# A change to a kernel

A Trainium2 kernel in Tile. Each change is traced through the code before it is run; then its result is given, and at the end why.

## The inputs

From the reference program:

~~~python
D_MODEL = 1024
BATCH = 1
SEQ = 512
DEPTH = 1
HG_HEADS = 4
HG_DK = 128
HG_DV = 128
HG_WIDTH = HG_HEADS * HG_DK
HG_CHUNK = 64
DA_HEADS = 4
DA_HEAD = 64
DA_VDIM = 2 * DA_HEAD
DA_QK_WIDTH = DA_HEADS * 2 * DA_HEAD
DA_WIDTH = DA_HEADS * DA_VDIM
Q_BLOCK = 128
ROPE_THETA = 10000.0
N_GROUPS = 4
EXPERTS_PER_GROUP = 8
N_EXPERTS = N_GROUPS * EXPERTS_PER_GROUP
TOP_K = 2
D_FF_EXPERT = 512
MOE_BLOCK = 128
EPS = 1e-6
IN_COLS = 4 * HG_WIDTH + 2 * DA_QK_WIDTH + DA_WIDTH + 2 * D_MODEL
N_MEM = 256
RMS_EPS = 1e-6
RW_HEADS = 8
RW_HEAD_DIM = 64
RW_WIDTH = RW_HEADS * RW_HEAD_DIM
RW_DECAY_LORA = 64
RW_AAA_LORA = 64
RW_GATE_LORA = 128
RW_GN_EPS = 64e-5
DSA_HEADS = 8
DSA_HEAD_DIM = 64
DSA_WIDTH = DSA_HEADS * DSA_HEAD_DIM
DSA_KV_RANK = 128
IDX_HEADS = 4
IDX_DIM = 64
IDX_TOPK_MAX = 256
X_HEADS = 4
X_HEAD_DIM = 256
X_WIDTH = X_HEADS * X_HEAD_DIM
N_EXPERTS_2 = N_GROUPS * EXPERTS_PER_GROUP
TOP_K_INNER = 2
D_EXPERT = 512
MOE_BLOCK_2 = 256
RW_COLS = sum(RW_SIZES)
def setup_inputs(seed=0):
    out = dict(first_inputs(seed))
    for name, value in second_inputs(seed + 1).items():
        if name != "x":
            out[name + "_2"] = value
    return out
def setup_inputs(seed=0):
    import zlib
    import numpy as np
    out = dict(_drawn_inputs(seed))
    spreads = {}
    factors = {'rw_w2_2': 5.525,
     'rw_a0_2': 3.102,
     'rw_k_k_2': 4.039,
     'rw_k_a_2': 3.235,
     'rw_ln_w_2': 3.67,
     'rw_ln_b_2': 5.35,
     'kv_norm_2': 5.374,
     'b_gate_2': 8.0,
     'norm_cross_2': 6.153,
     'norm_mem_2': 7.185,
     'b_router_g_2': 50.6,
     'b_router_e_2': 31.152,
     'norm_final_2': 7.755,
     'norm_ffn_2': 8.0}
    for name, (base, spread) in spreads.items():
        noise = np.random.default_rng([zlib.crc32(name.encode()), seed]).standard_normal(out[name].shape)
        drawn = base * np.exp(spread * noise) if base else spread * noise
        out[name] = jnp.asarray(drawn.astype(out[name].dtype))
    for name, factor in factors.items():
        out[name] = (out[name] * factor).astype(out[name].dtype)
    return out
~~~

## The kernel

This version passes the check below. Parts that the changes do not touch are left out, as marked.

~~~python
from contextlib import ExitStack
import itertools
import math
import numpy as np
import concourse.bass as bass
import concourse.tile as tile
from concourse import mybir
import concourse._compat as _compat
def _quiet(msg, *args, **kwargs):
    pass
_compat.warn_once_per_call_stack = _quiet
_compat.log.warn_once_per_call_stack = _quiet
# ... lines 13 to 26 left out
D = 1024
# ... lines 28 to 55 left out
        self.parts, self.at, self.n = [], {}, 0
    def add(self, name, a):
        self.at[name] = (self.n, a.shape[1])
# ... lines 59 to 62 left out
def prep(inp):
    g = {k: np.asarray(v) for k, v in inp.items()}
    A = {}
    A["x"] = np.ascontiguousarray(g["x"].reshape(4, 128, D))
# ... lines 67 to 89 left out
    ck = np.concatenate([w[:, 2688:2756], np.zeros((D, 60), np.float32), w[:, 2304:2432]], axis=1)
# ... lines 91 to 109 left out
    A["mem"] = np.ascontiguousarray(g["mem_2"].reshape(2, 128, D))
# ... lines 111 to 140 left out
class Net:
    def __init__(self, tc, ins, out, at, dump=None):
        self.tc, self.nc, self.I, self.out, self.at = tc, tc.nc, ins, out, at
        self.dump = dump or {}
        self.es = ExitStack()
        self.pinned, self.late, self.moe_pool = False, None, None
        self.todo, self.ready, self.cur, self.rest, self.bufs = [], [], [], [], {}
# ... lines 148 to 151 left out
    def split(self, hi, lo, src, scale=None, lo_eng=None):
# ... lines 153 to 159 left out
    def pin(self, i):
        if self.pinned:
            self.tc.keep_in_program_order(i)
    def mm(self, *a, **k):
        self.pin(self.nc.tensor.matmul(*a, **k))
# ... lines 165 to 169 left out
    def persistent(self):
        tc, nc, es = self.tc, self.nc, self.es
        self.P = es.enter_context(tc.tile_pool(name="persist", bufs=1))
        self.ps = es.enter_context(tc.tile_pool(name="ps", bufs=1, space=PSUM))
        P = self.P
        self.acc = P.tile([128, 4, D], F32, name="acc")
# ... lines 176 to 198 left out
        return self.ps.tile(list(shape), dt, name="ps_" + tag, tag=tag, bufs=bufs)
    def banks(self, *tags):
        self.bset, self.nbank = tags, -1
    def _norm_tile(self, x, out, wk, junk):
# ... lines 203 to 205 left out
        nc.scalar.activation(ss[:, 1:2], ss[:, 0:1], AF.Sqrt, scale=1.0 / D, bias=self.eps)
# ... lines 207 to 213 left out
    def half_square(self, t, i, junk, vector=False):
        self._square(vector, junk, self.acc[:, t, i * 512:(i + 1) * 512], self.nq[:, i, t:t + 1])
    def sqrt_table(self):
        self.tc.keep_in_program_order(self.nc.scalar.activation(self.nq[:, 2, 0:1], self.eps, AF.Sqrt))
    def row_scale(self):
        nc, nq = self.nc, self.nq
        with self.tc.high_priority():
            nc.vector.tensor_add(nq[:, 2, :], nq[:, 0, :], nq[:, 1, :])
            nc.scalar.activation(nq[:, 2, :], nq[:, 2, :], AF.Sqrt, scale=1.0 / D, bias=self.eps)
            nc.vector.reciprocal(self.r, nq[:, 2, :])
    def _norm4(self, outs):
        with self.tc.high_priority():
            for t in range(4):
                r = self.r[:, t:t + 1]
                if t == 1:
                    self.nc.scalar.activation(outs[t], self.acc[:, t, :], AF.Copy, scale=r)
                else:
                    self.nc.vector.tensor_scalar(outs[t], self.acc[:, t, :], r, None, op0=ALU.mult)
    def _norm_tp(self, xs, gain, hi, lo):
# ... lines 233 to 238 left out
        for k, b in enumerate(banks):
            nc.scalar.activation(hi[:, k, :w], b[:, :w], AF.Copy, scale=gain[:, k:k + 1])
            nc.vector.scalar_tensor_tensor(lo[:, k, :w], b[:, :w], gain[:, k:k + 1], hi[:, k, :w].bitcast(F32),
                                           op0=ALU.mult, op1=ALU.subtract)
    def tok_sums(self, b, sq, c, ind):
        g = ind.shape[1]
        for t in range(4):
            self.nc.tensor.matmul(b[:, t, c:c + g], sq[:, t * 128:(t + 1) * 128], ind, start=True, stop=True)
# ... lines 247 to 258 left out
    def wslot(self, src, pool, tag="wslot", n=None):
        k = src.shape[1] // 512
        t = pool.tile([128, k, 512], F32, name="wslot", tag=tag, bufs=self.bufs.get((pool, tag)))
# ... lines 262 to 270 left out
    def ahead(self, n):
        while self.todo and len(self.ready) < n:
            pool, tag = next(self.where)
            pool = {"late": self.late, "moe": self.moe_pool}.get(pool, pool)
            src, c = self.todo.pop(0)
            self.ready.append(self.wslot(src, pool, tag, c))
# ... lines 277 to 325 left out
    def dense1(self, rings, late):
        tc, nc, I = self.tc, self.nc, self.I
# ... lines 328 to 332 left out
        self.plan(halves(I["wd1"], 0, 27), [], [(es.enter_context(tc.tile_pool(name="ring1", bufs=2)), "wslot")])
# ... lines 334 to 338 left out
        xin = big("C", (128, 4, D))
# ... lines 340 to 352 left out
        with tc.high_priority():
            for t in range(4):
                self._norm_tile(xin[:, t, :], xin[:, t, :], wk, junk=self.acc[:, t, :])
        self._norm_tp([xin[:, t, :] for t in range(4)], col("norm_mix"), hT[0], hT[1])
        raw = self.acc
# ... lines 358 to 361 left out
        mn = big("D", (128, 2, D))
# ... lines 363 to 377 left out
        for k in range(8):
# ... lines 379 to 381 left out
            nc.scalar.activation(mT[:, k, :], b, AF.Copy, scale=self.nmem[:, k:k + 1])
# ... lines 383 to 419 left out
        for t in range(4):
            sq = k4([128, 1024])
            nc.gpsimd.tensor_mul(sq, raw[:, t, :], raw[:, t, :])
            nc.vector.reduce_sum(ss[:, t], sq.rearrange("p (i h d) -> p i h d", i=2, h=8), axis=AX.X)
        nc.scalar.activation(ss, ss, AF.Sqrt, scale=1.0 / 64, bias=self.eps)
# ... lines 425 to 445 left out
        def scales(r):
            nc.scalar.activation(r, r, AF.Sqrt, scale=1.0 / 128, bias=self.eps)
            nc.vector.reciprocal(r, r)
        rd = A.tile([128, 4, 8], F32, name="onr", bufs=2)
        for h in range(4):
            vh = dv[:, :, h * 128:(h + 1) * 128]
            aT = B.tile([128, 4, 512], F32, name="aT", bufs=2)
            for i in range(4):
# ... lines 454 to 459 left out
                for m, b in enumerate(sb):
# ... lines 461 to 464 left out
                    nc.scalar.activation(pe[:, :n], b[:, :n], AF.Exp, scale=0.125, bias=st[:, 2 + m:3 + m],
# ... lines 466 to 479 left out
            sq = k4([128, 512])
            nc.scalar.activation(sq, b, AF.Square)
            b = self.bank("a", (128, 4, 2))
            self.tok_sums(b, sq, 0, one2)
# ... lines 484 to 493 left out
        th = big("D")
        dense(8, hT, "T", lambda j, b: nc.scalar.activation(th[:, j, :], b, AF.Tanh, scale=0.5))
# ... lines 496 to 510 left out
        av = self.acc.rearrange("p t n -> p (t n)")
# ... lines 512 to 515 left out
        for h in range(4):
# ... lines 517 to 525 left out
            nc.scalar.activation(dr, dr, AF.Exp, scale=-1.0)
            nc.gpsimd.tensor_mul(krel[:, h, :], kk[:, h, :], dr)
            nc.scalar.activation(de, de, AF.Exp, scale=-1.0)
# ... lines 529 to 540 left out
        for m in range(4):
# ... lines 542 to 577 left out
            sq = k2([128, 4, 128])
            nc.scalar.activation(sq, bo, AF.Square)
            b = self.bank("a", (128, 8))
            for h in range(4):
                nc.tensor.matmul(b[:, 2 * h:2 * h + 2], sq[:, h, :], one2, start=True, stop=True)
# ... lines 583 to 586 left out
        def gate(i):
            gt[i] = big("gt%d" % i)
            dense(8, hT, "T", lambda j, b: nc.scalar.activation(gt[i][:, j, :], b, AF.Tanh, scale=0.5))
        for i in range(4):
            gate(i)
        yh = [big("D", dt=F32R), big("E", dt=F32R)]
        og = B.tile([128, 4, 512], F32, name="aT", bufs=2)
        def ev_og(j, b):
            s = og[:, j, :]
            nc.scalar.activation(s, b, AF.Tanh, scale=0.5)
# ... lines 597 to 611 left out
        for i in range(2):
            def ev_hg(j, b, i=i):
# ... lines 614 to 617 left out
                nc.scalar.activation(mx[0][:, c, :], t, AF.Copy, scale=0.5)
# ... lines 619 to 621 left out
        for t in range(4):
            nc.scalar.dma_start(self.acc[:, t, :], I["x"][t])
# ... lines 624 to 626 left out
        late()
        m32 = self.late.tile([128, 8, 256], F32, name="m32", tag="xg")
        nc.scalar.dma_start(m32, self.memd)
        self.mem = [self.late.tile([128, 2, 4, 256], F32R, name="ms", tag="wslot", bufs=3) for _ in range(2)]
        for i in range(2):
            def ev_o(j, b, i=i):
                a = self.acc[:, j, i * 512:(i + 1) * 512]
# ... lines 634 to 657 left out
    def keys_values(self):
        nc = self.nc
        self.kvd = self.dram.tile([2, 2, 128, 4, 256], F32, name="kvd")
        t = self.late.tile([128, 4, 512], F32R, name="kvo", tag="xg")
# ... lines 662 to 689 left out
    def route_half(self, i, tmp, fill=None):
# ... lines 691 to 695 left out
        if i:
            xl = self.late.tile([128, 4, 512], F32, name="xl", tag="xg")
# ... lines 698 to 705 left out
        for t in range(4):
# ... lines 707 to 709 left out
            for k in range(4):
                c = i * 512 + k * 128
                self.pin(nc.tensor.transpose(b[:, k * 128:(k + 1) * 128], self.acc[:, t, c:c + 128], self.c("ident")))
# ... lines 713 to 725 left out
        for t in range(4):
            self._square(0 if i else t, tmp([128, 512]), self.acc[:, t, i * 512:(i + 1) * 512], self.rs[:, t, i:i + 1])
        rs = self.rs
        if i:
            for t in range(4):
                nc.scalar.activation(rs[:, t, 3:4], rs[:, t, 1:2], AF.Sqrt, scale=1.0 / D, bias=rs[:, t, 2:3])
# ... lines 732 to 734 left out
        else:
            nc.scalar.activation(rs[:, 0, 3:4], rs[:, 0, 0:1], AF.Sqrt)
            nc.vector.tensor_scalar(rs[:, :, 2], rs[:, :, 0], 1.0 / D, 1e-6, op0=ALU.mult, op1=ALU.add)
# ... lines 738 to 740 left out
    def moe(self, W, ring, after=None):
        tc, nc = self.tc, self.nc
        es = ExitStack()
        L = es.enter_context(tc.tile_pool(name="moe", bufs=1))
        self.moe_pool = es.enter_context(tc.tile_pool(name="ringm", bufs=NM))
        acc, cm, br, rs, lps, gain = self.acc, self.cm, self.br, self.rs, self.lps, self.gain
# ... lines 747 to 753 left out
        xgs = lambda: self.late.tile([128, 8, 256], F32, name="xg", tag="xg")
        yys = lambda: self.late.tile([128, 2, D], F32R, name="yy", tag="yy", bufs=1)
# ... lines 756 to 760 left out
        xs = [L.tile([128, 4, D], F32R, name="xs%d" % i) for i in range(2)]
        for t in range(4):
            r = rs[:, t, 4:5]
            if t < 2:
                nc.scalar.activation(xs[0][:, t, :], acc[:, t, :], AF.Copy, scale=r)
                nc.vector.scalar_tensor_tensor(xs[1][:, t, :], acc[:, t, :], r, xs[0][:, t, :].bitcast(F32),
                                               op0=ALU.mult, op1=ALU.subtract)
            else:
                x = L.tile([128, D], F32, name="xn", tag="oh")
                nc.scalar.activation(x, acc[:, t, :], AF.Copy, scale=r)
# ... lines 771 to 797 left out
        M = L.tile([128, 4, 2, 32], F32, name="M", tag="s1")
# ... lines 799 to 812 left out
        mt = L.tile([128, 4, 2, 32], F32, name="mt", tag="hidT")
# ... lines 814 to 821 left out
        key = L.tile([128, 4, 2], F32, name="key")
        nc.vector.scalar_tensor_tensor(key, mf[:, :, 0:2], 64.0, rk[:, 0], op0=ALU.mult, op1=ALU.add)
        nc.vector.scalar_tensor_tensor(key, rk[:, 1], 1984.0, key, op0=ALU.mult, op1=ALU.add)
# ... lines 825 to 827 left out
        gm = L.tile([128, 4, 32, 2], F32R, name="gm")
        def weights():
            g2 = L.tile([128, 4, 4], F32, name="ge2")
            nc.vector.tensor_tensor(g2, lg[:, :, 0:4], mv[:, 0, :, 0:1].broadcast_to([128, 4, 4]), op=ALU.subtract)
            nc.scalar.activation(g2, g2, AF.Exp)
            gw = L.tile([128, 8, 4], F32, name="gw")
            nc.vector.reduce_sum(gw[:, 0, :], g2, axis=AX.X)
            nc.vector.reciprocal(gw[:, 1, :], gw[:, 0, :])
            nc.vector.tensor_sub(gw[:, 2, :], mv[:, 1, :, 1], mv[:, 1, :, 0])
            nc.scalar.activation(gw[:, 3, :], gw[:, 2, :], AF.Exp)
            nc.vector.tensor_scalar(gw[:, 4, :], gw[:, 3, :], 1.0, None, op0=ALU.add)
            nc.vector.reciprocal(gw[:, 5, :], gw[:, 4, :])
            nc.vector.tensor_mul(G[:, :, 0], gw[:, 1, :], gw[:, 5, :])
            nc.vector.tensor_mul(G[:, :, 1], G[:, :, 0], gw[:, 3, :])
            nc.vector.tensor_tensor(mt, M, G[:, :, :, None].broadcast_to([128, 4, 2, 32]), op=ALU.mult)
            nc.vector.tensor_add(M[:, :, 0, :], mt[:, :, 0, :], mt[:, :, 1, :])
            self.split(gm[:, :, :, 0], gm[:, :, :, 1], M[:, :, 0, :])
        def gather(oh, n, xg, ks=range(8)):
            for k in ks:
                b = self.bank("a")
                for t in range(4):
                    for i in range(2):
                        self.mm(b[:, :n], xs[i][:, t, k * 128:(k + 1) * 128], oh[:, t, :n],
                                start=(t == 0 and i == 0), stop=(t == 3 and i == 1))
                nc.scalar.activation(xg[:, k, :n], b[:, :n], AF.Copy, scale=gain[:, k:k + 1])
        def scat(sid):
            S = L.tile([128, 512], F32R, name="S")
            nc.vector.tensor_scalar(S, krow[:, 0, :], sid, None, op0=ALU.is_equal)
            nc.vector.scalar_tensor_tensor(S, krow[:, 1, :], sid, S.bitcast(F32), op0=ALU.is_equal, op1=ALU.add)
            return S
        def up(xg, c0, ws, last=False):
            m = 128 // len(ws)
            hb = []
            for j in range(2):
                b = self.bank("d%d" % j)
                for k in range(8):
                    if last and k % 4 == 0 and (j or k):
                        self.warm("d2", 50, self.oneb)
                    for e, w in enumerate(ws):
                        r = slice(e * m, e * m + m)
                        self.mm(b[r, :], xg[:, k, c0 + e * m:c0 + e * m + m], w(2 * j + k // 4)[:, k % 4, :],
                                start=(k == 0), stop=(k == 7))
                hb.append(b)
            s1 = L.tile([128, 512], F32, name="s1")
            nc.scalar.activation(s1, hb[0], AF.Silu)
            nc.vector.tensor_mul(s1, hb[1], s1)
            return s1
        def turned(s1):
            b = self.bank("d2", (128, 4, 128))
            for f in range(4):
                self.pin(nc.tensor.transpose(b[:, f, :], s1[:, f * 128:(f + 1) * 128], ident))
            hT = L.tile([128, 4, 128], F32, name="hidT")
            nc.scalar.activation(hT, b, AF.Copy)
            return hT
        def runs(last):
            x = (0, 512, 768, 1024) if last else (0, 512, 1024)
            return [slice(*x) for x in zip(x, x[1:])]
        def down(hT, ws, gcol, last=False):
            m = 128 // len(ws)
            yy = yys()
            y = [yy[:, i, :] for i in range(2)]
            for c in runs(last):
                b = self.bank("a")[:, :c.stop - c.start]
                for f in range(4):
                    for e, w in enumerate(ws):
                        r = slice(e * m, e * m + m)
                        self.mm(b[r, :], hT[:, f, r], w(4 + c.start // 512)[:, f, c.start % 512:c.start % 512 + b.shape[1]],
                                start=(f == 0), stop=(f == 3))
                nc.scalar.activation(y[0][:, c], b, AF.Copy, scale=gcol)
                nc.vector.scalar_tensor_tensor(y[1][:, c], b, gcol, y[0][:, c].bitcast(F32),
                                               op0=ALU.mult, op1=ALU.subtract)
            return y
        def scatter(S, y, done=lambda t, c: None, last=False):
            for c in runs(last):
                for t in range(4):
                    b = self.bank("a")[:, :c.stop - c.start]
                    for i in range(2):
                        self.mm(b, S[:, t * 128:(t + 1) * 128], y[i][:, c], start=(i == 0), stop=(i == 1))
                    nc.vector.tensor_add(acc[:, t, c], acc[:, t, c], b)
                    done(t, c)
# ... lines 908 to 914 stand in the diff
            n = nc.values_load(exi[0:1, 16:17], min_val=0, max_val=15)
            with tc.For_i(0, n):
                e = nc.values_load(exi[0:1, 0:1], min_val=0, max_val=31)
                io = L.tile([128, 128], F32, name="x_io", tag="s1")
                nc.vector.memset(io, -1.0)
                nc.vector.tensor_scalar(io[:, 0:64], iota[:, 0:64], xt[:, 1, 0:1], None, op0=ALU.add)
                nc.vector.tensor_add(sid[0:64], pidx[0:64], xt[0:64, 1, 0:1])
                oh = L.tile([128, 4, 256], F32R, name="oh")
                og = L.tile([128, 2, 128], F32, name="x_og", tag="hidT")
                bg = self.bank("d2", (128, 2))
                for t in range(4):
                    nc.vector.tensor_scalar(oh[:, t, 0:128], io, key[:, t, 0:1], None, op0=ALU.is_equal)
                    nc.vector.scalar_tensor_tensor(oh[:, t, 0:128], io, key[:, t, 1:2], oh[:, t, 0:128].bitcast(F32),
                                                   op0=ALU.is_equal, op1=ALU.add)
                    for j in range(2):
                        nc.vector.tensor_scalar(og[:, j, :], io, key[:, t, j:j + 1], G[:, t, j:j + 1],
                                                op0=ALU.is_equal, op1=ALU.mult)
                    nc.vector.tensor_add(og[:, 0, :], og[:, 0, :], og[:, 1, :])
                    nc.tensor.matmul(bg, og[:, 0, :], onec, start=(t == 0), stop=(t == 3))
                gc = L.tile([128, 1], F32, name="gc", bufs=4)
                nc.vector.tensor_copy(gc, bg[:, 0:1])
                xg = xgs()
                gather(oh, 128, xg)
                ws = {}
                def w(i):
                    if i not in ws:
                        ws[i] = self.wslot(W[e, i], ring)
                    return ws[i]
                y = down(turned(up(xg, 0, [w])), [w], gc)
# ... lines 944 to 949 stand in the diff
                nc.vector.tensor_copy(xt[:, 0, 0:15], xt[:, 3, 0:15])
                nc.vector.tensor_copy(exi[:, 0:15], xt[:, 3, 0:15])
        krow = L.tile([128, 2, 512], F32, name="krow", tag="krow")
        gcs = []
        def blocks():
            ex = L.tile([128, 4, 32], F32, name="ex")
            e7 = L.tile([128, 32, 16], F32, name="e7", tag="oh")
            nc.vector.tensor_tensor(e7[:, :, 0:7], cnt[:, :, None].broadcast_to([128, 32, 7]),
                                    m64[:, None, :].broadcast_to([128, 32, 7]), op=ALU.is_gt)
            nc.vector.reduce_sum(ex[:, 0, :], e7[:, :, 0:7], axis=AX.X)
            nc.vector.memset(ex[:, 1, :], 1.0)
            nc.vector.tensor_tensor_scan(ex[:, 2, :], ex[:, 1, :], ex[:, 0, :], 0.0, op0=ALU.mult, op1=ALU.add)
            xt = L.tile([128, 4, 16], F32, name="xt")
            i16 = iota[:, 0:16]
            e8 = e7.rearrange("p e i -> p (e i)").rearrange("p (i e) -> p i e", e=32)
            nc.vector.tensor_tensor(e8, i16[:, :, None].broadcast_to([128, 16, 32]),
                                    ex[:, 2, None, :].broadcast_to([128, 16, 32]), op=ALU.is_ge)
            nc.vector.reduce_sum(xt[:, 0, :], e8, axis=AX.X)
            nc.vector.tensor_tensor(e8, e8, ex[:, 0, None, :].broadcast_to([128, 16, 32]), op=ALU.mult)
            nc.vector.reduce_sum(xt[:, 1, :], e8, axis=AX.X)
            nc.vector.tensor_sub(xt[:, 1, :], i16, xt[:, 1, :])
            nc.vector.tensor_scalar(xt[:, 1, :], xt[:, 1, :], 2048.0, 2048.0, op0=ALU.mult, op1=ALU.add)
            nc.vector.scalar_tensor_tensor(xt[:, 1, :], xt[:, 0, :], 64.0, xt[:, 1, :], op0=ALU.mult, op1=ALU.add)
            nc.vector.tensor_scalar(xt[:, 0, :], xt[:, 0, :], 31.0, None, op0=ALU.min)
            exi = L.tile([128, 17], I32, name="exi")
            nc.vector.tensor_copy(exi[:, 0:16], xt[:, 0, :])
            nc.vector.tensor_copy(exi[:, 16:17], ex[:, 2, 31:32])
# ... lines 977 to 983 stand in the diff
                nc.vector.scalar_tensor_tensor(oh[:, t, :], iota[:, 0:256], kq[:, t, 1:2], oh[:, t, :].bitcast(F32),
                                               op0=ALU.is_equal, op1=ALU.add)
            return oh
        def gates(oh):
            b = self.bank("a", (128, 2, 2, 2))
            for q in range(2):
                for t in range(4):
                    e = 2 * (len(gcs) + q)
                    self.mm(b[:, q].rearrange("p e i -> p (e i)"), oh[:, t, q * 128:q * 128 + 128],
                            gm[:, t, e:e + 2, :].rearrange("p e i -> p (e i)"), start=(t == 0), stop=(t == 3))
            gc = L.tile([128, 2], F32, name="gc", bufs=4)
            for e in range(2):
                r = slice(e * 64, e * 64 + 64)
                nc.vector.reduce_sum(gc[r], b[r, :, e, :], axis=AX.X)
            gcs.extend([gc[:, 0:1], gc[:, 1:2]])
        oh, xgb, steps = onehot(0), [xgs()], iter(())
        self.filled(32)
        self.banks("a0", "a1", "a2", "a3", "d3")
        gather(oh, 256, xgb[0])
        self.pinned = True
        for p in range(16):
            q, last = p // 2, p == 15
            ws = {}
            def half(e):
                def w(i):
                    while (i, e) not in ws:
                        n = len(ws)
                        ws[n // 2, n % 2] = self.next()
                    return ws[i, e]
                return w
            hs = [half(0), half(1)]
            s1 = up(xgb[q], (p % 2) * 128, hs, last)
            units = []
            if p == 0:
                weights()
                for j in range(2):
                    b = self.bank("a")
                    for t in range(4):
                        self.pin(nc.tensor.transpose(b[:, t * 128:(t + 1) * 128],
                                                     key[:, t, j:j + 1].to_broadcast([128, 128]), ident))
                    nc.scalar.activation(krow[:, j, :], b, AF.Copy)
                gates(oh)
                oh = onehot(2)
            elif p < 14:
                if p % 2 == 0 or p == 1:
                    gates(oh)
                    xgb.append(xgs())
                units = range(8) if p == 1 else range(4 * (p % 2), 4 * (p % 2) + 4)
            gather(oh, 256, xgb[-1], units)
            if not units:
                for _ in range(4):
                    next(steps, None)
            hT = turned(s1)
            for _ in steps:
                pass
            sid = L.tile([128, 1], F32, name="sid", bufs=2)
            nc.vector.tensor_scalar(sid, pidx, 128.0 * p, None, op0=ALU.add)
            S = scat(sid)
            if last:
                self.sqrt_table()
            y = down(hT, hs, gcs[p], last)
            def done(t, c):
# ... lines 1046 to 1051 stand in the diff
                xt, exi = blocks()
            if p % 2 and p < 13:
                oh = onehot(p + 3)
        for _ in steps:
            pass
        if not after:
# ... lines 1058 to 1063 stand in the diff
        a = [W[2 * p + e, i] for p in range(16) for i in range(6) for e in range(2)]
        return a[:-2] + [(x, 256) for x in a[-2:]]
    def dense2(self):
        tc, nc, I = self.tc, self.nc, self.I
        es = ExitStack()
        A = es.enter_context(tc.tile_pool(name="d2a", bufs=1))
        wk = es.enter_context(tc.tile_pool(name="d2w", bufs=1))
        self.plan(halves(I["wd2"], 0, 27), [], [(es.enter_context(tc.tile_pool(name="ring2", bufs=2)), "wslot")])
        k2 = lambda shape, dt=F32: wk.tile(shape, dt, name="k2", bufs=4)
        k3 = lambda shape, dt=F32: wk.tile(shape, dt, name="k3", bufs=3)
        big = lambda tag, shape=(128, 4, 512), dt=F32: A.tile(list(shape), dt, name=tag, tag=tag)
        dense = lambda nk, act, mode, evac, pre="d", pool=(): self.dense(nk, act, mode, evac, wk, split_bufs=3, pre=pre, pool=pool)
        ident = self.c("ident")
        n = sum(v[1] for v in self.at["cols2"].values())
        cols = A.tile([128, n], F32, name="cols2")
        nc.scalar.dma_start(cols, I["cols2"])
        col = lambda nm: self.col(cols, "cols2", nm)
        X4 = big("X4", (128, 2048))
        bd64, mgram = A.tile([128, 128], F32, name="bd64"), X4[:, 1856:1984]
        nc.scalar.dma_start(bd64, self.col(I["consts2"], "consts2", "bd64"))
        nc.scalar.dma_start(mgram, self.col(I["consts2"], "consts2", "mgram"))
        hT = [big("hT%d" % i, (128, 8, 512), F32R) for i in range(2)]
        self.pinned = True
        self.warm("d1", 90, self.oneb)
        self.pinned = False
        xn = big("X2", (128, 4, D))
        self._norm4([xn[:, t, :] for t in range(4)])
        self._norm_tp([xn[:, t, :] for t in range(4)], col("norm_mix_2"), hT[0], hT[1])
        xd = self.dram.tile([128, 4, D], F32, name="xd")
        nc.scalar.dma_start(xd, self.acc)
        lora = big("lora", (128, 512))
        nc.scalar.dma_start(lora, I["lora"])
        kvn = X4[:, 1600:1728]
        r2 = I["rows2"]
        nc.gpsimd.dma_start(kvn, bass.AP(tensor=r2.tensor, offset=r2.offset, ap=[[0, 128], [1, 128]]))
        cc = X4[:, 1984:2030]
        omu, hw0, ha0, oka, hbg, hka = cc[:, 0:14], cc[:, 14:18], cc[:, 18:22], cc[:, 22:26], cc[:, 26:42], cc[:, 42:46]
        nc.vector.tensor_scalar(omu, col("shift_mu_2"), -1.0, 1.0, op0=ALU.mult, op1=ALU.add)
        nc.vector.tensor_scalar(hw0, col("rw_w0_2"), 0.5, None, op0=ALU.mult)
        nc.vector.tensor_scalar(ha0, col("rw_a0_2"), 0.5, None, op0=ALU.mult)
        nc.vector.tensor_scalar(hka, col("rw_k_a_2"), 0.5, None, op0=ALU.mult)
        nc.vector.tensor_scalar(oka, hka, -1.0, 1.0, op0=ALU.mult, op1=ALU.add)
        nc.vector.tensor_scalar(hbg, col("b_gate_2"), 0.5, None, op0=ALU.mult)
        mu = col("shift_mu_2")
        def shifted(dst, b, j):
            nc.scalar.activation(dst, b, AF.Copy, scale=omu[:, j:j + 1])
            nc.vector.scalar_tensor_tensor(dst[:, 1:512], b[:, 0:511], mu[:, j:j + 1], dst[:, 1:512],
                                           op0=ALU.mult, op1=ALU.add)
        D1 = big("pT", (128, 2048))
        qix = D1[:, 0:1024].rearrange("p (h t) -> p h t", h=2)
        kix = D1[:, 1024:1536]
        ckw = D1[:, 1536:2048].rearrange("p (t n) -> p t n", t=4)
        xw = big("xw", (128, 512))
        xg = A.tile([128, 512], F32, name="xg")
        def ev_misc(j, b):
            if j < 2:
                shifted((xw, xg)[j], b, 12 + j)
            else:
                nc.scalar.activation(qix[:, j - 2, :], b, AF.Copy)
        dense(8, hT, "T", ev_misc)
        rr, kr, vr = big("r"), big("k"), big("v")
        dense(8, hT, "T", lambda j, b: shifted(kr[:, j, :], b, 4 + j))
        AR = self.acc.rearrange("p t n -> p (t n)").rearrange("p (q c s n) -> p q c s n", q=4, c=8, s=2)
        BK = big("X2", (128, 4, 8, 2, 64))
        v4 = lambda t: t.rearrange("p (c t) -> p c t", t=64)
        v5 = lambda t: t.rearrange("p (m u t) -> p m u t", u=2, t=64)
        B3 = BK.rearrange("p q (m u) s n -> p q m (u s) n", u=2)
        kx, bx = B3[:, :, :, 0:4:3, :], B3[:, :, :, 1:3, :]
        hs = A.tile([128, 4, 8], F32, name="hs")
        pair = bd64[:, 0:128:64]
        bn = self.bank("a", (128, 4, 8))
        for p in range(4):
            sq = k2([128, 512])
            nc.scalar.activation(sq, kr[:, p, :], AF.Square, scale=col("rw_k_k_2")[:, p:p + 1])
            self.tok_sums(bn, sq, 2 * p, pair)
        nc.scalar.activation(hs, bn, AF.Sqrt)
        nc.vector.tensor_scalar(hs, hs, 1e-12, 2.0, op0=ALU.max, op1=ALU.mult)
        nc.vector.reciprocal(hs, hs)
        nc.scalar.activation(xw[0:64], xw[0:64], AF.Tanh)
        nc.scalar.activation(xg, xg, AF.Tanh, scale=0.5)
# ... lines 1144 to 1147 left out
        for p in range(4):
# ... lines 1149 to 1152 left out
            nc.scalar.activation(ld, wb[0], AF.Tanh, scale=0.5, bias=hw0[:, p:p + 1])
            th = tmp[:, p, 1]
            nc.scalar.activation(th, wb[1], AF.Tanh, scale=0.5, bias=ha0[:, p:p + 1])
# ... lines 1156 to 1161 left out
            nc.scalar.activation(cum, cum, AF.Exp, scale=-1.0)
# ... lines 1163 to 1216 left out
        nc.vector.tensor_scalar(xg, xg, 0.5, 0.5, op0=ALU.mult, op1=ALU.add)
# ... lines 1218 to 1246 left out
        def ev_ck(j, b):
# ... lines 1248 to 1252 left out
            nc.scalar.activation(wT, b[64:68], AF.Copy, scale=1.0 / 16)
# ... lines 1254 to 1288 left out
        def select():
            for i in range(1, 4):
# ... lines 1291 to 1294 left out
                for _ in range(16):
                    self.pin(nc.vector.max(m8, sc[:, :n]))
                    self.pin(nc.vector.match_replace(sc[:, :n], m8, sc[:, :n], -3.0e38))
# ... lines 1298 to 1351 left out
        sq = k3([128, 512])
        for t in range(4):
            nc.scalar.activation(sq[:, 0:128], ckw[:, t, :], AF.Square, accum_out=cs[:, 0, t:t + 1])
        nc.scalar.activation(cs[:, 0, :], cs[:, 0, :], AF.Sqrt, scale=1.0 / 128, bias=self.eps)
# ... lines 1356 to 1363 left out
        def ev_g(i, j, b):
            nc.scalar.activation(gt[i][:, j, :], b, AF.Tanh, scale=0.5, bias=hbg[:, 4 * i + j:4 * i + j + 1])
# ... lines 1366 to 1372 left out
        for c in range(8):
# ... lines 1374 to 1394 left out
            if c < 7:
# ... lines 1396 to 1403 left out
                for e in range(2):
                    x = slice(e * 64, e * 64 + 64)
                    if c:
                        self.pin(nc.vector.tensor_add(Sn[x, :, x], Sn[x, :, x], bs[x]))
# ... lines 1408 to 1437 left out
        for p in range(4):
            sq = k2([128, 512])
            nc.scalar.activation(v4(sq), AR[:, p, :, 1, :], AF.Square)
            self.tok_sums(bn, sq, 2 * p, pair)
        nc.scalar.activation(gs, bn, AF.Sqrt, scale=1.0 / 64, bias=e64)
# ... lines 1443 to 1467 left out
        for p in range(4):
            bo_ = self.bank(("d3", "a3")[p % 2])
            for i in range(4):
# ... lines 1471 to 1476 left out
                for e, b in enumerate(sb):
# ... lines 1478 to 1482 left out
                    nc.scalar.activation(pe[:, :n], b[:, :n], AF.Exp, scale=0.125, bias=st[:, 1:2], accum_out=st[:, 2:3])
# ... lines 1484 to 1509 left out
        for i in range(2):
            def ev_b(j, b, i=i):
# ... lines 1512 to 1515 left out
                nc.scalar.activation(mx[0][:, c, :], t, AF.Copy, scale=0.5)
# ... lines 1517 to 1519 left out
        nc.scalar.dma_start(self.acc, xd)
        for i in range(2):
            def ev_o(j, b, i=i):
                a = self.acc[:, j, i * 512:(i + 1) * 512]
                nc.vector.tensor_add(a, a, b)
                self.half_square(j, i, k2([128, 512]))
# ... lines 1526 to 1529 left out
        self.warm("a0", 120, self.oneb)
        self.pinned = False
        self.row_scale()
        es.close()
    def cross(self, rings, late):
        tc, nc, I = self.tc, self.nc, self.I
        es = ExitStack()
        A = es.enter_context(tc.tile_pool(name="xa", bufs=1))
        rings([I["wd2"][j] for j in range(35, 43)])
        ex = ExitStack()
        B = ex.enter_context(tc.tile_pool(name="xb", bufs=1, side="right"))
        k2 = lambda shape: A.tile(shape, F32, name="k2", bufs=4)
        ident = self.c("ident")
        n = sum(v[1] for v in self.at["cols2"].values())
        cols = A.tile([128, n], F32, name="cols2")
        nc.scalar.dma_start(cols, I["cols2"])
        col = lambda nm: self.col(cols, "cols2", nm)
        hT = [A.tile([128, 8, 512], F32R, name="hT0"), B.tile([128, 8, 512], F32R, name="hT1")]
        xn = [x[:, t, :] for x in (B.tile([128, 2, D], F32, name="xn%d" % i, tag="q%d" % i) for i in range(2)) for t in range(2)]
        self._norm4(xn)
        self._norm_tp(xn, col("norm_cross_2"), hT[0], hT[1])
        oT = []
        self.ahead(2)
        for i in range(2):
            kv = [[B.tile([128, 4, 256], F32R, name="kv%d%d" % (v, x)) for x in range(2)] for v in range(2)]
            for v, (hi, lo) in enumerate(kv):
                raw = lo.bitcast(F32)
                (nc.gpsimd if i else nc.sync).dma_start(raw, self.kvd[v, i])
                for k in range(4):
                    self.split(hi[:, k, :], lo[:, k, :], raw[:, k, :], lo_eng=nc.gpsimd)
            kT, vM = kv[0], [t.rearrange("p (m k) n -> p m (k n)", m=2) for t in kv[1]]
            qT = [B.tile([128, 4, 512], F32R, name="q%d" % x) for x in range(2)]
            self.dense(8, hT, "T", lambda j, b: self.split(qT[0][:, j, :], qT[1][:, j, :], b), A, split_bufs=3)
            oT.append(A.tile([128, 2, 4, 512], F32R, name="oT%d" % i, tag="hT0" if i else "oT"))
            for h in range(2):
                pT = [B.tile([128, 2, 512], F32R, name="xpT%d" % x, bufs=1) for x in range(2)]
                for g in range(2):
                    b = self.bank("a0", (128, 2, 256))
                    for u in range(2):
                        for d in range(2):
                            k, t = 2 * h + d, slice((2 * g + u) * 128, (2 * g + u + 1) * 128)
                            self.mm3(b[:, u, :], [x[:, k, t] for x in qT], [x[:, k, :] for x in kT], d == 0, d == 1)
                    st = A.tile([128, 4, 2], F32, name="st", bufs=4)
                    nc.vector.reduce_max(st[:, 0, :], b, axis=AX.X)
                    nc.vector.tensor_scalar(st[:, 1, :], st[:, 0, :], -1.0 / 16, None, op0=ALU.mult)
                    pe = k2([128, 2, 256])
                    for u in range(2):
                        nc.scalar.activation(pe[:, u, :], b[:, u, :], AF.Exp, scale=1.0 / 16, bias=st[:, 1, u:u + 1],
                                             accum_out=st[:, 2, u:u + 1])
                    nc.vector.reciprocal(st[:, 3, :], st[:, 2, :])
                    nc.vector.tensor_tensor(pe, pe, st[:, 3, :, None].broadcast_to([128, 2, 256]), op=ALU.mult)
                    b = self.bank("a1", (128, 2, 256))
                    for u in range(2):
                        for j in range(2):
                            nc.tensor.transpose(b[:, j, u * 128:(u + 1) * 128], pe[:, u, j * 128:(j + 1) * 128], ident)
                    t = slice(g * 256, (g + 1) * 256)
                    self.split(pT[0][:, :, t], pT[1][:, :, t], b)
                for d in range(2):
                    b = self.bank("a%d" % (2 + d))
                    k = 2 * h + d
                    for m in range(2):
                        self.mm3(b, [x[:, m, k * 128:(k + 1) * 128] for x in vM], [x[:, m, :] for x in pT], m == 0, m == 1)
                    self.split(oT[i][:, 0, k, :], oT[i][:, 1, k, :], b)
        ex.close()
        late()
        act = [[oT[k // 4][:, x, k % 4, :] for k in range(8)] for x in range(2)]
        for i in range(2):
            def ev_o(j, b, i=i):
                a = self.acc[:, j, i * 512:(i + 1) * 512]
                nc.vector.tensor_add(a, a, b)
            self.dense(8, act, "N", ev_o, A, split_bufs=3)
            self.route_half(i, k2)
        es.close()
    def final_gain(self, space):
        self.gf = space.rearrange("p k n -> p (k n)")[:, 0:D]
        r2 = self.I["rows2"]
        self.nc.sync.dma_start(self.gf, bass.AP(tensor=r2.tensor, offset=r2.offset + 128, ap=[[0, 128], [1, D]]))
    def final(self):
        tc, nc, I = self.tc, self.nc, self.I
        with tc.tile_pool(name="fin", bufs=1) as A:
# ... lines 1610 to 1621 stand in the diff
    N.persistent()
    def rings(es, n, table, name, first):
        pre = es.enter_context(tc.tile_pool(name="route", bufs=1, side="right"))
        o, w = at[table][name]
        N.route_load(pre, I["wr%d" % n], I["br%d" % n], I[table][:, o:o + w])
        x, y = [(es.enter_context(tc.tile_pool(name="ring" + c, bufs=b, side="right")), "wslot")
                for c, b in (("x", 2), ("y", NRING))]
        w = N.pairs(I["wm%d" % n])
        k = len(first)
        z, yy, xg, m = ("late", "wslot"), ("late", "yy"), ("late", "xg"), ("moe", "wslot")
        seq = [x] * 2 + [y] * NRING
        if k == 11:
            turn = [x] * 2 + [y] + [m] * NM + [y] * (NRING - 1) + [z] * 3
            seq += [z, yy]
        else:
            seq += [z] * 3 + [x] * 2 + [y] + [yy] + [y] * 5 + [xg] + [m] * NM
            turn = [y] + [z] * 3 + [x] * 2 + [y] * (NRING - 1) + [m] * NM
        N.plan(first + w, seq, turn)
        r.append(x[0])
    def late(es):
        N.late = es.enter_context(tc.tile_pool(name="late", bufs=2, side="right"))
        N.bufs = {(N.late, "wslot"): 3, (N.late, "yy"): 1}
    es, r = ExitStack(), []
    N.dense1(lambda first: rings(es, 1, "cols1", "norm_moe", first), lambda: late(es))
    N.d("x1", N.acc)
    N.moe(I["wm1"], r.pop())
    es.close()
    N.banks("a0", "a1", "a2", "a3")
    N.d("x2", N.acc)
    N.dense2()
    N.d("h1", N.acc)
    es = ExitStack()
    N.cross(lambda first: rings(es, 2, "cols2", "norm_ffn_2", first), lambda: late(es))
    N.d("h2", N.acc)
    N.moe(I["wm2"], r.pop(), after=N.final_gain)
    N.d("h3", N.acc)
    N.final()
    es.close()
    N.es.close()
_NAMES = ["x", "wd1", "wr1", "br1", "wm1", "cols1", "rows1", "rope", "consts", "constsm", "consts2",
          "wd2", "wr2", "br2", "wm2", "cols2", "rows2", "mem", "lora", "g2", "wukv"]
def kernel(**inputs):
    import concourse.bacc as _bacc
    from concourse.bass_utils import run_bass_kernel_spmd as _run
    A = prep(inputs)
    at = A.pop("_at")
    nc = _bacc.Bacc("TRN2", target_bir_lowering=False, num_devices=1, dynamic_dma_scratch_size=8192)
    I = {}
    arrays = {}
    for name in _NAMES:
        a = np.ascontiguousarray(A[name])
        arrays["in_%s_dram" % name] = a
        I[name] = nc.dram_tensor("in_%s_dram" % name, a.shape, mybir.dt.from_np(a.dtype), kind="ExternalInput").ap()
    out = nc.dram_tensor("out_0_dram", (4, 128, D), F32, kind="ExternalOutput").ap()
    with tile.TileContext(nc, schedule_with_timeline_sim=True) as tc:
        net(tc, I, out, at)
    r = _run(nc, [arrays], core_ids=[0])
    return r.results[0]["out_0_dram"].reshape(1, T, D)
~~~

## The check

Each version is built for the chip and then run in the instruction-level simulator with its race detector on. The run must end, and the outputs must be finite and agree with the reference within bounds. A version can fail by a data race, a semaphore race, a deadlock, NaN or inf, wrong values, a read of memory that it has not written, or a refusal by the build. The simulator fills memory that was never written with NaN and refuses most reads of bytes that still belong to an earlier tile. Tile gives a tile its slot at its first write; tiles of one tag take their slots in the order in which the code first writes them, while other ready work may be reordered; a deadlock over slots is found when the kernel is built.

## Change 1, to the kernel above

~~~diff
--- before.py
+++ after.py
@@ -908,7 +908,12 @@
                     yield
         def square(t, c):
             if c.stop % 512 == 0:
-                self.half_square(t, c.stop // 512 - 1, L.tile([128, 512], F32, name="sq", tag="s1"), t == 3 and c.stop == D)
+                v = t > 1 and c.stop == D
+                self.half_square(t, c.stop // 512 - 1, L.tile([128, 512], F32, name="sq", tag="hidT" if v else "s1"), v)
+        def gained():
+            if after:
+                for t in range(2):
+                    nc.vector.tensor_mul(self.z[:, t, :], acc[:, t, :], self.gf)
         def extra():
             sid = L.tile([128, 1], F32, name="x_sid")
             nc.vector.memset(sid, -1.0)
@@ -944,6 +949,7 @@
                 for _ in scatter(scat(sid), y, square):
                     pass
                 self.row_scale()
+                gained()
                 nc.vector.tensor_copy(xt[:, 2, 0:15], xt[:, 1, 1:16])
                 nc.vector.tensor_copy(xt[:, 1, 0:15], xt[:, 2, 0:15])
                 nc.vector.tensor_copy(xt[:, 3, 0:15], xt[:, 0, 1:16])
@@ -977,7 +983,7 @@
             return xt, exi
         def onehot(p):
             kq = L.tile([128, 4, 2], F32, name="kq", bufs=2)
-            nc.vector.tensor_scalar(kq, key, -128.0 * p, None, op0=ALU.add)
+            self.pin(nc.vector.tensor_scalar(kq, key, -128.0 * p, None, op0=ALU.add))
             oh = L.tile([128, 4, 256], F32R, name="oh")
             for t in range(4):
                 nc.vector.tensor_scalar(oh[:, t, :], iota[:, 0:256], kq[:, t, 0:1], None, op0=ALU.is_equal)
@@ -1046,6 +1052,7 @@
                 if last:
                     if t == c.start == 0 and after:
                         after(xgs())
+                        self.z = self.late.tile([128, 2, D], F32, name="z", tag="wslot", bufs=3)
                     square(t, c)
             steps = scatter(S, y, done, last)
             if p == 1:
@@ -1058,6 +1065,7 @@
             self.warm("d0", 110, self.oneb)
         self.pinned = False
         self.row_scale()
+        gained()
         extra()
         es.close()
     def pairs(self, W):
@@ -1610,12 +1618,11 @@
             ys = [A.tile([128, D], F32, name="y%d" % t) for t in range(4)]
             for t in range(4):
                 x, r = self.acc[:, t, :], self.r[:, t:t + 1]
-                if t == 1:
-                    nc.scalar.activation(ys[t], x, AF.Copy, scale=r)
-                    nc.gpsimd.tensor_mul(ys[t], ys[t], self.gf)
+                if t < 2:
+                    nc.scalar.activation(ys[t], self.z[:, t, :], AF.Copy, scale=r)
                 else:
                     nc.vector.scalar_tensor_tensor(ys[t], x, r, self.gf, op0=ALU.mult, op1=ALU.mult)
-            for t in (0, 2, 3, 1):
+            for t in (0, 2, 1, 3):
                 nc.sync.dma_start(self.out[t], ys[t])
 def net(tc, I, out, at, dump=None):
     N = Net(tc, I, out, at, dump)
~~~

### Trace

1. The hunks, in order.
 - `square`: the junk tile `sq` gets tag `hidT` instead of `s1` when `v = t > 1 and c.stop == D`, and the vector flag covers t=2 as well as t=3.
 - `gained()` is new: under `after`, two vector multiplies `self.z[:, t, :] = acc[:, t, :] * self.gf` for t=0,1.
 - `extra`: `gained()` is added in the `For_i` body after `row_scale`.
 - `onehot`: the write of `kq` goes through `self.pin`.
 - `done`: `self.z` is made as [128, 2, D] F32 in `self.late`, tag `wslot`, bufs 3.
 - end of `moe`: `gained()` between `row_scale()` and `extra()`.
 - `final`: t=0 and 1 become `activation(ys[t], self.z[:, t, :], Copy, scale=r)`; the gpsimd multiply goes; the output DMAs go in order 0, 2, 1, 3.

2. `square`, which halves it covers. With `last`, `runs` gives 0-512, 512-768, 768-1024. `c.stop % 512 == 0` holds for the first and third runs. First run: c.stop=512, v is False for every t, i=0, tag `s1`. Third run: c.stop=1024, i=1; t=0,1 use `s1` and t=2,3 use `hidT` with vector True. In `extra`, the runs are 0-512 and 512-1024, with the same two results. Every `nq[:, i, t]` is still written once per pass, so `row_scale` reads eight written columns. The middle run 512-768 does no square, yet its columns are in acc before the third run's square of the same t, since `done(t, c)` follows the add for (t, c). The sums are complete.

3. Is the vector form legal for t=2? `half_square` passes the flag to `_square`, whose body is left out. The operands differ from those of t=3 only in the acc row and nq column; the junk shape [128, 512] F32 is unchanged. The printed operands add no new kind of access.

4. `hidT` slot: does anything live hold it? L has bufs=1. The tiles of that tag are `mt` ([128,4,2,32], 256 floats), `hT` ([128,4,128], 512 floats) and `x_og` (256 floats). `sq` has 512 floats, 2 KiB per partition, so the slot does not grow. At p=15 the code writes `hT = turned(s1)`, then `down(hT, ...)` reads it in both matmul operands' loops, and only then are the scatter steps drained by `for _ in steps`. Every reader of `hT` is earlier in program order than `sq`, and the scatter needs `y`, which those reads produce. In `extra`, the order per trip is `x_og`, `hT`, `sq` t=2, `sq` t=3; `x_og` is last read by the `bg` matmuls, before `turned`. Each `sq` is last touched by its own square. Each next tile waits only on earlier instructions, so no cycle arises.

5. `self.z`, its creation. The diff puts it under `if t == c.start == 0 and after`, beside `after(xgs())`. That is met once, at t=0 and the run starting at 0 of p=15. In the first `moe`, `after` is None, z is not made, and `gained` does nothing under its own `if after`. In the second call, `after=N.final_gain`, so z and `self.gf` both exist before `gained()` is traced, as `for _ in steps: pass` runs first. Does the p=15 generator reach that point? Its `done` is called for (0, 0-512) first, and the loop after the p loop drains it. Yes.

6. z's slot. `self.late` `wslot` tiles are `wslot` tiles [128, k, 512]. The multiplies index `w(...)[:, k % 4, :]`, so k=4 and a tile is 2048 floats, 8 KiB. z is 2×1024 floats, also 8 KiB. `N.bufs` gives 3 for (late, wslot), and z passes 3. No space growth.

7. Does z wait on a slot that is never freed? z's first write is in `gained`, after all `self.next()` calls of p=15. The three late slots hold at most streamed weights, and those are consumed by `up` and `down` matmuls up to p=15. z's writes need acc, hence the final scatter, hence `y`, hence those very matmuls. Could a weight load come later into late `wslot`? In `extra` the loads use `self.wslot(W[e, i], ring)`, with `ring = r.pop()`, which is `x[0]`, the ringx pool, not late. So z keeps its slot until `final`. The late pool belongs to `es` of `net`, closed after `N.final()`, so z is live when read.

8. `self.gf`, first reader moved. It is now read in `gained`, long before `final`. Its writer is the sync DMA in `final_gain` into the view `space.rearrange("p k n -> p (k n)")[:, 0:D]`, 1024 of 2048 floats. The Trainium skill's DMA page says the full completion count means the data has landed; Tile supplies that wait from the tracked write. gf sits in one of the two `xg` buffers of late, and `extra`'s `xg = xgs()` can take the other, since earlier `xgb` tiles are finished by their last `up`. gf is still read in `final`, so its slot is not released.

9. `For_i` in `extra`. `n` may be 0; z is then the value from the `gained()` before it. With n at least 1, each trip adds into acc, repeats the squares, calls `row_scale`, then `gained` rewrites both rows of z from the new acc. Is z stale against r in any trip? No, both are rebuilt after the scatter is drained by `for _ in scatter(...)`. z and acc come from outside the loop, as `sid` and `xt` do, and their first writes precede the loop. Nothing unwritten is read in the body: z is only written there, and gf was filled before.

10. Legality of the new vector multiplies. All three operands are F32 in SBUF, 128 partitions from partition 0, [128, 1024]. The skill's warning about two SBUF inputs in different start quadrants does not apply, because both start at quadrant 0. The neighbours on VectorE are `reciprocal` of r before and, in the loop, the `xt` copy after; they share no bytes with z.

11. The pinned `kq`. `self.pin` calls `keep_in_program_order` on the instruction that `tensor_scalar` returns; `self.pin(nc.vector.max(...))` shows a vector instruction as a valid argument. In the second `moe`, `onehot(0)` runs before `self.pinned = True`, so it stays free. `onehot(2)` at p=0 and those at p=1, 3, ..., 11 are pinned. Can the pin close a cycle? `kq` needs `key`, written before the loop, and one of two `kq` slots, freed by the `oh` writes of the call two earlier. At p=3, `onehot(6)` needs the slot of `onehot(2)`, whose readers also precede it. The `oh` writes need the one `oh` slot, freed by `gates` and both half gathers; at p=2 units are 0-3, at p=3 units are 4-7, both before `onehot(6)` in the code. All needed work is earlier in program order, and a program-order constraint runs the same way. Whatever engines the ordering spans, printed edges all point backward.

12. `final`. ys[0], ys[1] = z·r = acc·gf·r, the product that the others form as (x·r)·gf. F32 rounding differs by an ulp or so. `scale=r` is a [128,1] column as in `_norm4`. r is last set by `row_scale`, before z or with it. No gpsimd instruction touches ys any more. Each output DMA reads its own ys[t], and (0, 2, 1, 3) names all four rows once.

13. Weighing. The riskiest new access is z placed in the streaming tag `wslot`, with gf read early. It closes on `ws[i] = self.wslot(W[e, i], ring)`, which keeps later loads off the late pool, and on z's first write following every `next()`. The pinning of `kq` carries some residual risk from unseen builder behaviour, but no printed edge closes a cycle. The forecast is that the version passes.

Verdict before the run: it passes the check (chance of passing: 88 in 100).

### Result

The version passed the check. It also gave the right result on a Trainium2 chip.

## Why change 1 passed

A near version deadlocked:

~~~text
DeadlockException: Deadlock detected!
Tile wslot_16815 (needed by I-16816, InstDMACopy from kernel.py::263) is waiting for a slot of tag 'wslot' (without tag= or offset=, a tile's tag is its name) of pool 'ringx' (bufs=2); all of that tag's slots are held by wslot_16802, wslot_16808.
Tile xg_16720 (needed by I-16730, InstActivation from kernel.py::852) is waiting for a slot of tag 'xg' (without tag= or offset=, a tile's tag is its name) of pool 'late' (bufs=2); all of that tag's slots are held by xg_16577, xg_16579.
Tile ps_d3_16771 (needed by I-16772, InstMatmult from kernel.py::164) is waiting for a slot of tag 'd3' of pool 'ps' (bufs=1); all of that tag's slots are held by ps_d3_16721.
[cut]
~~~

From that version to this one:

~~~diff
--- before.py
+++ after.py
@@ -1053,5 +1053,5 @@
                     if t == c.start == 0 and after:
                         after(xgs())
-                        self.z = xgs().rearrange("p k n -> p (k n)").rearrange("p (t n) -> p t n", t=2)
+                        self.z = self.late.tile([128, 2, D], F32, name="z", tag="wslot", bufs=3)
                     square(t, c)
             steps = scatter(S, y, done, last)
~~~

The riskiest point is the slot that `self.z` holds until `final`. The kernel takes it with `self.late.tile([128, 2, D], F32, name="z", tag="wslot", bufs=3)`. Its first write comes in `gained()`, after the last streamed weight has been requested, and `extra` loads its weights with `self.wslot(W[e, i], ring)` from `ringx`. No later tile in the printed code asks for a `late` `wslot` slot, so holding one to the end blocks nobody.

The near version took z with `xgs()`. Tag `xg` of `late` has bufs=2. `after(xgs())` already gives one slot to `self.gf`, and z took the other; both are read in `final`. The body of `extra` then runs `xg = xgs()` and `gather(oh, 128, xg)`. The message shows `xg_16720`, needed by an InstActivation, waiting while `xg_16577` and `xg_16579` hold the tag; these are likely gf and z. They are freed only by instructions after the loop, which must follow it. The waits on `ringx` `wslot` and bank `d3` are likely consequences: `up` cannot consume weights without `xg`, and `gather` cannot empty its banks.

The deciding rule, from Tile's slot allocation and this message, is that a tile keeps its slot at least until its last access, read or write. Even a runtime count of zero does not help, since the body is scheduled at build.

The trace in hindsight. Steps 7 and 8 decided it: step 7 kept z off the loads of `extra`, and step 8 left the second `xg` buffer for `xg = xgs()`, the very buffer whose loss stalled the near version. Step 4 is loose in "reads it in both matmul operands' loops": in `down`, `hT[:, f, r]` is the first operand only, and the second is the weight; its conclusion stands. No other false step was found. Steps 2 and 3 rested on the left-out body of `_square`, and step 11 on unseen builder behaviour for the pin; the pass settles that these build and give right values in the simulator, and the separate chip run gave the right result too.

To carry over. When a change keeps a tile alive to the end of the kernel, count the slots of its tag against every later tile of that tag, including those inside a loop body that may run zero times. In the near version two long-lived tiles in a two-slot tag starved the loop.
